# A change to a kernel

A Trainium2 kernel in Tile. Each change is traced through the code before it is run; then its result is given, and at the end why.

## The inputs

From the reference program:

~~~python
D_MODEL = 1024
BATCH = 1
SEQ = 1024
DEPTH = 1
PLE_DIM = 256
WIDTH_A = 1024
CONV_A = 3
WIDTH_B = 1024
CONV_B = 31
N_GROUPS = 4
EXPERTS_PER_GROUP = 8
N_EXPERTS = N_GROUPS * EXPERTS_PER_GROUP
TOP_K_IN_GROUP = 2
D_EXPERT = 512
ROW_BLOCK = 128
EPS = 1e-6
IN_COLS = 3 * WIDTH_A + 2 * WIDTH_B + 2 * D_MODEL
kernel_name = "hybrid_conv_conformer_hiermoe_ple"
_drawn_inputs = setup_inputs
def setup_inputs(seed: int = 0) -> dict:
    key = jax.random.key(seed)
    ks = jax.random.split(key, 32)
    n = lambda k, shape, s: jax.random.normal(k, shape, jnp.float32) * s
    L, D = DEPTH, D_MODEL
    return {
        "x": n(ks[0], (BATCH, SEQ, D), 1.0),
        "p": n(ks[1], (DEPTH, BATCH, SEQ, PLE_DIM), 1.0),
        "mix_norm_g": 1.0 + n(ks[2], (L, D), 0.02),
        "w_in": n(ks[3], (L, D, IN_COLS), D ** -0.5),
        "conv_a_w": n(ks[4], (L, CONV_A, WIDTH_A), CONV_A ** -0.5),
        "w_out_a": n(ks[5], (L, WIDTH_A, D), WIDTH_A ** -0.5),
        "conv_b_w": n(ks[6], (L, CONV_B, WIDTH_B), CONV_B ** -0.5),
        "conv_b_b": n(ks[7], (L, WIDTH_B), 0.02),
        "ln_b_g": 1.0 + n(ks[8], (L, WIDTH_B), 0.02),
        "ln_b_b": n(ks[9], (L, WIDTH_B), 0.02),
        "w_out_b": n(ks[10], (L, WIDTH_B, D), WIDTH_B ** -0.5),
        "b_gate": n(ks[11], (L, 2 * D), 0.02),
        "w_o": n(ks[12], (L, D, D), D ** -0.5),
        "ffn_norm_g": 1.0 + n(ks[13], (L, D), 0.02),
        "w_router_group": n(ks[14], (L, D, N_GROUPS), D ** -0.5),
        "b_router_group": n(ks[15], (L, N_GROUPS), 0.01),
        "w_router_expert": n(ks[16], (L, D, N_EXPERTS), D ** -0.5),
        "b_router_expert": n(ks[17], (L, N_EXPERTS), 0.01),
        "w_exp_gate": n(ks[18], (L, N_EXPERTS, D, D_EXPERT), D ** -0.5),
        "w_exp_up": n(ks[19], (L, N_EXPERTS, D, D_EXPERT), D ** -0.5),
        "w_exp_down": n(ks[20], (L, N_EXPERTS, D_EXPERT, D), D_EXPERT ** -0.5),
        "ple_norm_g": 1.0 + n(ks[21], (L, D), 0.02),
        "w_ple_gate": n(ks[22], (L, D, D), D ** -0.5),
        "w_ple_proj": n(ks[23], (L, PLE_DIM, D), PLE_DIM ** -0.5),
        "final_norm_g": 1.0 + n(ks[24], (D,), 0.02),
    }
def setup_inputs(seed=0):
    import zlib
    import numpy as np
    out = dict(_drawn_inputs(seed))
    spreads = {}
    factors = {'conv_b_b': 3.19,
     'ln_b_g': 4.443,
     'ln_b_b': 10.896,
     'b_gate': 4.237,
     'b_router_group': 64.0,
     'b_router_expert': 20.176,
     'ple_norm_g': 64.0,
     'final_norm_g': 8.122,
     'ffn_norm_g': 3.361}
    for name, (base, spread) in spreads.items():
        noise = np.random.default_rng([zlib.crc32(name.encode()), seed]).standard_normal(out[name].shape)
        drawn = base * np.exp(spread * noise) if base else spread * noise
        out[name] = __import__('jax').numpy.asarray(drawn.astype(out[name].dtype))
    for name, factor in factors.items():
        out[name] = (out[name] * factor).astype(out[name].dtype)
    return out
~~~

## The kernel

This version passes the check below. Parts that the changes do not touch are left out, as marked.

~~~python
from contextlib import ExitStack
import concourse.bass as bass
import concourse.tile as tile
from concourse import mybir
from concourse.bass_primitives_rust import RegisterHandles
from concourse._compat import with_exitstack
from concourse.expressions_rust import RuntimeValue
from concourse.masks import make_identity
F32 = mybir.dt.float32
F32R = mybir.dt.float32r
BF16 = mybir.dt.bfloat16
I32 = mybir.dt.int32
U32 = mybir.dt.uint32
AF = mybir.ActivationFunctionType
OP = mybir.AluOpType
AX = mybir.AxisListType
PSUM = bass.MemoryType.PSUM
DRAM = bass.MemoryType.DRAM
T = 1024
D = 1024
NT = 8
KT = 8
KB = 31
NE = 32
DE = 512
CAP = 1024
EPS = 1e-6
# ... lines 28 to 35 stand in the diff
AHEAD = 5
PASSES = ((0, 0), (0, 1), (1, 0))
PARTS = 4
RETIRE = 42
SIZES = (18, 19, 21, 22)
A0, A1, A2, B1, B2, B3 = range(6)
KINDS = {
    "L": (((32, A0),),),
    "N": (((64, A0),),),
    "S": (((64, A0), (32, B1)),),
    "M": (((128, A0),),),
    "X": (((128, A0), (32, A1)),),
    "B": (((128, A0), (128, A1)),),
    "A": (((64, A2),), ((32, B3),), ((128, A0), (128, A1))),
}
FIXED = 3
SLOTS = "NLLLNSNSNBLXNLMLALLNBNLLNMLLNLSL"
UNITS = [(s, blocks) for s, k in enumerate(SLOTS) for blocks in KINDS[k]]
ROWS = [sum(r for blocks in KINDS[k] for r, _ in blocks) for k in SLOTS]
BY_SIZE = sorted(range(FIXED, 32), key=lambda s: -ROWS[s])
@with_exitstack
def layer_kernel(ctx: ExitStack, tc: tile.TileContext, A, out, dbg=None):
    nc = tc.nc
    w_in = A["w_in"][0]
    dram = ctx.enter_context(tc.tile_pool(name="dram", bufs=1, space=DRAM))
    const = ctx.enter_context(tc.tile_pool(name="const", bufs=1))
    pairs = ctx.enter_context(ExitStack())
    psum = pairs.enter_context(tc.tile_pool(name="psum", bufs=1, space=PSUM))
    u_dram = dram.tile([8, 128, T], F32, name="u_dram")
    mixa_dram = dram.tile([8, 128, T], F32, name="mixa_dram")
    gb_dram = dram.tile([8, 128, T], F32, name="gb_dram")
    x2_dram = dram.tile([T, D], F32, name="x2_dram")
    h2_dram = dram.tile([T, D], F32, name="h2_dram")
    y_dram = dram.tile([2 * T, D], F32, name="y_dram")
    table = dram.tile([NE * CAP, 2], I32, name="table")
    def tpsum():
        return psum.tile([128, 512], F32, name="tp", bufs=2)
    def mpsum():
        return psum.tile([128, 2, 512], F32, name="mm", bufs=3)
    def flat(t):
        return t.rearrange("p a b -> p (a b)")
    def row_bcast(src, pool, name, eng):
        t = pool.tile([128, D], F32, name=name, bufs=1)
        eng.dma_start(t, bass.AP(tensor=src.tensor, offset=src.offset, ap=[[0, 128], [1, D]]))
        return t
    def split(h, l, src):
        nc.scalar.activation(h, src, AF.Copy)
        nc.vector.tensor_tensor(l, src, h.bitcast(F32), op=OP.subtract)
    def rstd_of(dst, ms):
        nc.gpsimd.tensor_scalar(dst, ms, EPS, None, op0=OP.add)
        nc.gpsimd.tensor_tensor(dst, dst, mhalf[:, :dst.shape[1]], op=OP.pow)
    def transpose4(src, o0, step=128, tp=None):
        tp = tpsum() if tp is None else tp
        for k in range(4):
            nc.tensor.transpose(tp[:, k * 128:(k + 1) * 128], src[:, o0 + k * step:o0 + k * step + 128], ident)
        return tp.rearrange("p (k t) -> p k t", k=4)
    ident = const.tile([128, 128], F32, name="ident")
    make_identity(nc, ident)
    mhalf = const.tile([128, 8], F32, name="mhalf")
    nc.gpsimd.memset(mhalf, -0.5)
    ones_col = const.tile([128, 1], F32, name="ones_col")
    nc.vector.memset(ones_col, 1.0)
    NV = 7
    V_MG, V_CB, V_LG, V_LB, V_GA, V_GB, V_PG = range(NV)
    gcol = const.tile([128, 8], F32, name="gcol")
    def vec(i, k):
        return vecs[:, i * 8 + k:i * 8 + k + 1]
    wtok = const.tile([128, NT, 2], F32, name="wtok")
    slots = const.tile([1, 2, NE], I32, name="slots")
    idx0 = const.tile([128, 2], I32, name="idx0")
    idxf = const.tile([128, 6, FIXED, 2], I32, name="idxf")
    idx = const.tile([128, 6, NE, 2], I32, name="idx")
    place = const.tile([NE, NE], F32, name="place")
    cap_row = const.tile([1, NE], F32, name="cap_row")
    srow = const.tile([1, 2, NE], F32, name="srow")
    iota_s = const.tile([1, NE], F32, name="iota_s")
    ovi = const.tile([1, 2 * NOV + 1], I32, name="ovi")
    const.tile([128, 104], F32, name="pad")
    big = ctx.enter_context(tc.tile_pool(name="big", bufs=1))
    mix = ctx.enter_context(ExitStack())
# ... lines 116 to 145 left out
    with tc.tile_pool(name="s0", bufs=1, side="right") as s0:
# ... lines 147 to 150 left out
        xs, first = [], []
        for tb in range(NT):
            if tb == 4:
                first = [wchunk(w_in, (4 - i) * D, load_only=True) for i in range(2)]
            xt = s0.tile([128, D], F32, name=f"xt{tb}")
            nc.sync.dma_start(xt, A["x"][0, tb * 128:(tb + 1) * 128, :])
            xs.append(xt)
# ... lines 158 to 162 left out
        def norm_rows(hf):
            for tb in range(hf * 4, hf * 4 + 4):
# ... lines 165 to 169 left out
                rs = s0.tile([128, 1], F32, name="rs", bufs=4)
                rstd_of(rs, ss)
                nc.vector.tensor_scalar(xs[tb], xs[tb], rs, None, op0=OP.mult)
        def hT_rows(hf, ks):
            cols = slice(hf * 512, (hf + 1) * 512)
            for k in ks:
# ... lines 176 to 178 left out
                nc.scalar.activation(hT[0][k][:, cols], tp, AF.Copy, scale=vec(V_MG, k))
                nc.vector.scalar_tensor_tensor(hT[1][k][:, cols], tp, vec(V_MG, k), hT[0][k][:, cols].bitcast(F32),
                                               op0=OP.mult, op1=OP.subtract)
        fps = []
        with tc.manual_schedule(engines={mybir.EngineType.Pool, mybir.EngineType.DVE, mybir.EngineType.Activation}):
# ... lines 184 to 189 left out
            split(*first[0])
            fps += [mpsum() for _ in range(2)]
            hT_rows(0, range(2))
            split(*first[1])
            hT_rows(0, range(2, KT))
            nc.vector.tensor_copy(gcol, vecs[:, V_PG * 8:V_PG * 8 + 8])
            for i in range(2):
                proj_half(first[i], fps[i], hT, 0)
# ... lines 198 to 203 left out
    for i in range(2):
        proj_half(first[i], fps[i], hT, 1)
# ... lines 206 to 285 left out
    nc.gpsimd.memset(idx[64:, 5], OOB)
    acum = rt.tile([128, NE], BF16, name="acum")
    nc.gpsimd.memset(acum, 0.0)
    with tc.tile_pool(name="s2", bufs=2) as s2:
# ... lines 290 to 309 left out
            return b
        def u_tile(cb):
            ut = s2.tile([128, T], F32, name="ut", bufs=2)
            nc.scalar.dma_start(ut, u_dram[cb])
            return ut
        def branch_a(ob):
            g = gate(5 * D, V_GA, ob)
            pa = proj(A["w_out_a"][0], ob * 128, Y)
            ma = s2.tile([128, T], F32, name="ma")
            nc.vector.tensor_tensor(ma, pa, g, op=OP.mult)
            nc.gpsimd.dma_start(mixa_dram[ob], ma)
        stat = s2.tile([128, T], F32, name="stat", bufs=1)
        for ob in range(4):
            branch_a(ob)
        for cb in range(0, 8):
            ut = u_tile(cb)
            if cb == 0:
                nc.scalar.activation(stat, ut, AF.Copy)
            else:
                nc.vector.tensor_tensor(stat, stat, ut, op=OP.add)
        mub = token_bcast(token_stat(stat, "mu"), "mub")
        for ob in range(4, 8):
            branch_a(ob)
        for cb in range(8):
            ut = u_tile(cb)
            nc.vector.tensor_tensor(ut, ut, mub, op=OP.subtract)
            if cb == 0:
                nc.scalar.activation(stat, ut, AF.Square)
            else:
                nc.scalar.activation(ut, ut, AF.Square)
                nc.vector.tensor_tensor(stat, stat, ut, op=OP.add)
        rs = token_stat(stat, "var")
        rstd_of(rs, rs)
        rsb = token_bcast(rs, "rsb")
        for ob in range(8):
            g = gate(6 * D, V_GB, ob)
            nc.gpsimd.dma_start(gb_dram[ob], g)
        S = Y
        for cb in range(8):
            ut = u_tile(cb)
            nc.vector.tensor_tensor(ut, ut, mub, op=OP.subtract)
            nc.vector.tensor_tensor(ut, ut, rsb, op=OP.mult)
            nc.scalar.activation(ut, ut, AF.Silu, scale=vec(V_LG, cb), bias=vec(V_LB, cb))
            split(S[0][cb], S[1][cb], ut)
        M = [a.rearrange("p (i k t) -> p i k t", i=2, k=KT) for a in bufA]
        for ob in range(8):
            pb = proj(A["w_out_b"][0], ob * 128, S)
            ma = s2.tile([128, T], F32, name="ma")
            nc.scalar.dma_start(ma, mixa_dram[ob])
            g = s2.tile([128, T], F32, name="g")
            nc.scalar.dma_start(g, gb_dram[ob])
            nc.vector.tensor_tensor(g, pb, g, op=OP.mult)
            nc.vector.tensor_tensor(ma, ma, g, op=OP.add)
            for tb in range(NT):
                split(M[tb][:, 0, ob], M[tb][:, 1, ob], ma[:, tb * 128:(tb + 1) * 128])
    E = mybir.EngineType
    hand = ctx.enter_context(ExitStack())
    hand.enter_context(tc.manual_schedule(engines={E.PE, E.Activation, E.DVE, E.SP}))
    WO = Y
    for k in range(KT):
        raw = wrawp.tile([128, D], F32, name="wraw")
        nc.sync.dma_start(raw, A["w_o"][0, k * 128:(k + 1) * 128, :])
        split(WO[0][k], WO[1][k], raw)
    front.close()
    mpw = ctx.enter_context(tc.tile_pool(name="mpw", bufs=1))
    s4 = mix.enter_context(tc.tile_pool(name="s4", bufs=2))
    s4x = mix.enter_context(tc.tile_pool(name="s4x", bufs=3))
    gf = row_bcast(A["ffn_norm_g"][0], s4, "gf", nc.sync)
    scat = []
    def mm_units(act, w, nk, done, halves=False):
        ps, units = [], []
        def unit(k, i, a, b, hf):
            if not ps or halves and (k, i) == (0, 0):
                ps.append(mpsum())
            nc.tensor.matmul(ps[-1][:, hf], act(a, k), w(b, k)[:, hf * 512:(hf + 1) * 512],
                             start=(k == 0 and i == 0), stop=(k == nk - 1 and i == 2))
            if (k, i) == (nk - 1, 2) and (halves or hf == 1):
                done(ps[-1], hf) if halves else done(ps[-1])
        order = [(k, i, hf) for k in range(nk) for i in range(3) for hf in range(2)]
        if halves:
# ... lines 390 to 396 stand in the diff
        for u in units:
            while due and due[0][0] <= clock[0]:
                due.pop(0)[1]()
            u()
            clock[0] += 1
    def later(n, f):
        due.append((clock[0] + n, f))
        due.sort(key=lambda t: t[0])
    def stats():
        return [s4.tile([128, n], F32, name=i, bufs=2) for i, n in (("ss", 2), ("rs", 1))]
    def square(x2, cols, ss):
        nc.scalar.activation(s4.tile([128, D], BF16, name="sq", bufs=1)[:, cols], x2[:, cols], AF.Square, scale=ROOT,
                             accum_out=ss)
    def rows_done(tb, ps):
        x2 = xin.pop(tb)
        nc.vector.tensor_tensor(x2, flat(ps), x2, op=OP.add)
        x2_store(tb, x2)
        ss, rs = stats()
        square(x2, slice(0, D), ss[:, 0:1])
        rstd_of(rs, ss[:, 0:1])
        R = {"h2T": s4.tile([128, KT, 128], F32, name="h2T", bufs=1)}
        at = (8, 18, 33)
        later(at[0], lambda: (route_transpose(x2, R, 0), route_transpose(x2, R, 4), h2_store(tb, x2, rs)))
        later(at[1], lambda: route_logits(tpsum(), R, range(KT)))
        later(at[1] + .1, lambda: route_top(tb, rs, R))
        later(at[2], lambda: route_rank(tb, R))
        later(at[2] + .1, lambda: route_weights(tb, R))
        for f in on_rows.get(tb, ()):
            f()
    def last_rows(tb):
        x2, R = xin.pop(tb), {}
        ss, rs = stats()
        def half_done(ps, hf):
            cols = slice(hf * 512, hf * 512 + 512)
            nc.vector.tensor_tensor(x2[:, cols], ps[:, hf], x2[:, cols], op=OP.add)
            square(x2, cols, ss[:, hf:hf + 1])
            if hf == 0:
                nc.gpsimd.tensor_scalar(ss[:, 0:1], ss[:, 0:1], EPS, None, op0=OP.add)
                later(12, lambda: R.update(h2T=s4.tile([128, KT, 128], F32, name="h2T", bufs=1)))
                later(12.1, lambda: route_transpose(x2, R, 0))
                later(18, lambda: route_logits(mpsum()[:, 0], R, range(4)))
            else:
# ... lines 439 to 455 stand in the diff
        tp, h2T = transpose4(x2, k0 * 128), R["h2T"]
        n = 2 if split else 4
# ... lines 458 to 467 stand in the diff
            nc.tensor.matmul(tp[:, :40], R["h2T"][:, k, :], wr[:, k, :], start=(k == 0), stop=(k == KT - 1))
    def route_top(tb, rs, R):
        lg = s4.tile([128, 40], F32, name="lg")
        nc.vector.scalar_tensor_tensor(lg, R["lg"][:, :40], rs, br, op0=OP.mult, op1=OP.add)
        gm = s4.tile([128, 8], F32, name="gm8")
        nc.vector.max(gm, lg[:, :8])
        gi = s4.tile([128, 8], U32, name="gi8")
        nc.vector.max_index(gi, gm, lg[:, :8])
        sm = s4.tile([128, 8], F32, name="sm")
        nc.vector.tensor_copy(sm[:, 0:1], gi[:, 0:1])
        pen = s4.tile([128, 4], F32, name="pen")
        nc.vector.tensor_scalar(pen, iota_e[:, :4], sm[:, 0:1], -1.0e30, op0=OP.not_equal, op1=OP.mult)
        sel = s4.tile([128, 4, 8], F32, name="sel")
        nc.vector.tensor_tensor(sel, lg[:, 8:40].rearrange("p (g e) -> p g e", g=4),
                                pen[:, :, None].to_broadcast([128, 4, 8]), op=OP.add)
        sel = sel.rearrange("p g e -> p (g e)")
        em = s4.tile([128, 8], F32, name="em8")
        nc.vector.max(em, sel)
        ei = s4.tile([128, 8], U32, name="ei8")
        nc.vector.max_index(ei, em, sel)
        ef = s4.tile([128, 2], F32, name="ef")
        nc.vector.tensor_copy(ef, ei[:, 0:2])
        oh = s4.tile([128, 2, NE], F32, name="oh")
        for k in range(2):
            nc.vector.tensor_scalar(oh[:, k], iota_e, ef[:, k:k + 1], None, op0=OP.is_equal)
        a = s4.tile([128, NE], BF16, name="a")
        nc.vector.tensor_tensor(a, oh[:, 0], oh[:, 1], op=OP.add)
        R.update(oh=oh, a=a, ef=ef, sm=sm, gm=gm, em=em, x=lg)
    def route_weights(tb, R):
        sm, gm, em, lg = (R[i] for i in ("sm", "gm", "em", "x"))
        nc.vector.tensor_scalar(sm[:, 1:2], gm[:, 0:1], -1.0, None, op0=OP.mult)
        nc.vector.tensor_tensor(sm[:, 2:3], em[:, 1:2], em[:, 0:1], op=OP.subtract)
        eg = s4.tile([128, 8], F32, name="eg")
        nc.scalar.activation(eg[:, :4], lg[:, :4], AF.Exp, bias=sm[:, 1:2], accum_out=sm[:, 3:4])
        nc.scalar.activation(sm[:, 4:5], sm[:, 2:3], AF.Exp)
        nc.vector.tensor_scalar(sm[:, 5:6], sm[:, 4:5], 1.0, sm[:, 3:4], op0=OP.add, op1=OP.mult)
        nc.vector.reciprocal(wtok[:, tb, 0:1], sm[:, 5:6])
        nc.vector.tensor_tensor(wtok[:, tb, 1:2], wtok[:, tb, 0:1], sm[:, 4:5], op=OP.mult)
    def place_firsts(tb, oh, tp):
        rk = s4.tile([128, 2], F32, name="rk")
        nc.vector.tensor_copy(rk[:, 0:1], tp[:, 0:1])
        nc.vector.tensor_tensor(rk[:, 1:2], oh[:, 0, 0:1], oh[:, 1, 0:1], op=OP.add)
        at = s4.tile([128, 64], F32, name="at")
        nc.vector.tensor_scalar(at, iota_r, rk[:, 0:1], rk[:, 1:2], op0=OP.is_equal, op1=OP.mult)
        nc.vector.scalar_tensor_tensor(payf[:, tb, 1:2], oh[:, 1, 0:1], float(T), payf[:, tb, 1:2],
                                       op0=OP.mult, op1=OP.add)
        if tb == NT - 1:
            place_sum(tb, at)
        else:
            later(9, lambda: place_sum(tb, at))
    def place_sum(tb, at):
        tp = tpsum()[:64, :2]
        nc.tensor.matmul(tp, at, payf[:, tb], start=True, stop=True)
        if tb == 0:
            nc.vector.tensor_copy(firsts, tp)
        elif tb < NT - 1:
            nc.vector.tensor_tensor(firsts, firsts, tp, op=OP.add)
        else:
            nc.vector.scalar_tensor_tensor(idx0[:64], tp, float(OOB), firsts, op0=OP.add, op1=OP.add)
            first.append(gather(XG[0][:ROWS[0]], idx0[:ROWS[0]]))
    def route_rank(tb, R):
        oh, a, ef = R["oh"], R["a"], R["ef"]
        tp = tpsum()
        nc.tensor.matmul(tp[:, :NE], tri, a, start=True, stop=False)
        nc.tensor.matmul(tp[:, :NE], ones_b, acum, start=False, stop=True)
        place_firsts(tb, oh, tp)
        pos = s4.tile([128, 2], F32, name="pos")
        scr = s4.tile([128, NE], F32, name="scr")
        for k in range(2):
            nc.vector.scalar_tensor_tensor(scr, tp[:, :NE], 1.0, oh[:, k], op0=OP.mult, op1=OP.mult,
                                           accum_out=pos[:, k:k + 1])
        dst = s4.tile([128, 2], I32, name="dst")
        nc.vector.scalar_tensor_tensor(dst, pos, float(NE), ef, op0=OP.mult, op1=OP.add)
        for k in range(2):
            st = nc.gpsimd.indirect_dma_start(
                out=table, out_offset=bass.IndirectOffsetOnAxis(ap=dst[:, k:k + 1], axis=0),
                in_=pay[:, tb, k, :], in_offset=None)
            for o in scat:
                tc.declare_no_dep(st.ins, o.ins, reason="each assignment has a row of its own")
            scat.append(st)
# ... lines 548 to 561 left out
        nc.vector.tensor_scalar(place, rank_row, col[:, 2:3], None, op0=OP.is_equal)
        return col
    def slot_rows(col):
        tp = tpsum()
        nc.tensor.matmul(tp[0:1, :NE], col[:, 1:2], place, start=True, stop=True)
        nc.tensor.matmul(tp[0:1, NE:2 * NE], e_col, place, start=True, stop=True)
        nc.vector.tensor_copy(slots.rearrange("p i s -> p (i s)"), tp[0:1, :2 * NE])
        nc.vector.tensor_copy(srow.rearrange("p i s -> p (i s)"), tp[0:1, :2 * NE])
    tv = table.rearrange("(c e) j -> c e j", e=NE)
    tiles = {}
    def tile_of(name, dt=F32):
        if tiles.get(name, (None, None))[1] is not dt:
            tiles[name] = ((mpw if name[0] in "cd" else big).tile([128, 2048], dt, name=name), dt)
        return tiles[name][0]
    XP = (mybir.EngineType.SP,)
    ORDER = list(range(6 * NE + 4))
    free = ["c0", "d0", "d1"] + [f"a{i}" for i in range(7)] + [f"b{i}" for i in range(8)] + ["a7"]
    held, loads = {}, []
    def chunk_src(c, e):
        if isinstance(e, int) and e == NE:
            return A["w_ple_gate"][0, c * 256:(c + 1) * 256, :]
        nk = 4 if c < 4 else 2
        name, r0 = (("w_exp_gate", "w_exp_up")[c % 2], (c // 2) * 512) if c < 4 else ("w_exp_down", (c - 4) * 256)
        if isinstance(e, int):
            return A[name][0, e, r0:r0 + nk * 128, :]
        w = A[name][0].rearrange("e r n -> (e r) n")
        return w[bass.ds(e * (w.shape[0] // NE) + r0, nk * 128), :]
    def load_raw(raw, src, nk):
        return nc.sync.dma_start(raw.rearrange("p (k n) -> p k n", k=nk), src.rearrange("(k p) n -> p k n", p=128))
    ids = {**{e: e for e in range(FIXED)}, NE: NE}
    def load(n=1, after=None, last=6 * NE):
        for _ in range(n):
            if free and ORDER and free[0][0] == "d" and ORDER[0] >= RETIRE:
                free.pop(0)
            if not free or not ORDER or ORDER[0] >= last:
                return
            q = ORDER.pop(0)
            c, s = q % 6, q // 6
            if s not in ids:
                ids[s] = nc.values_load(slots[:, 1, s:s + 1], engines=XP, min_val=0, max_val=NE - 1)
            held[q] = free.pop(0)
            ld = load_raw(tile_of(held[q]), chunk_src(c, ids[s]), 4 if c < 4 and s < NE else 2)
            if after is None and len(loads) >= AHEAD:
                after = loads[-AHEAD]
            if after is not None:
                tc.add_manual_dep(ld.ins, after.ins.name,
                                  mybir.DependencyInfo(mybir.DependencyClass.Sync, mybir.DependencyReason.DATA),
                                  reason="few loads under way at once, for the gathers' sake")
                after = None
            loads.append(ld)
    gone = set()
    def release(q):
        if q not in gone:
            gone.add(q)
            free.append(held[q])
    def wpart(q):
        return tile_of(held[q]).rearrange("p (k n) -> p k n", k=4 if q % 6 < 4 and q < 6 * NE else 2)
    xg2 = mpw.tile([128, D], F32, name="xg2")
    XG = [tile_of("c2")[:, :D], tile_of("c2")[:, D:], xg2]
    nc.gpsimd.memset(tile_of("c2"), 0.0)
    nc.gpsimd.memset(xg2, 0.0)
    def gather(xg, ix):
        return nc.gpsimd.indirect_dma_start(out=xg, out_offset=None, in_=h2_dram,
                                            in_offset=bass.IndirectOffsetOnAxis(ap=ix[:, 0:1], axis=0),
                                            bounds_check=T - 1, oob_is_err=False)
    n = []
    def sizes_load(e):
        v = nc.values_load(slots[:, 0, e:e + 1], engines=(E.Pool,), min_val=0, max_val=T)
        n.append(v)
    def on(v, *engines):
        regs = v.val
        return RuntimeValue.of_register_unchecked(RegisterHandles([regs[g] for g in engines]), min_val=0, max_val=T)
    first = []
    for i in range(NT):
        on_rows[i] = [lambda i=i: load(0 if i == NT - 1 else 1 if i else 4)]
    def x_in(tb):
        if tb < NT:
            xin[tb] = s4x.tile([128, D], F32, name="x2")
            nc.sync.dma_start(xin[tb], A["x"][0, tb * 128:(tb + 1) * 128, :])
    x_in(0)
# ... lines 642 to 668 stand in the diff
    pairs.close()
    banks = ctx.enter_context(tc.tile_pool(name="banks", bufs=1, space=PSUM))
    def bank(name):
        return banks.tile([128, 512], F32, name=name)
    mp = ctx.enter_context(tc.tile_pool(name="mp", bufs=1))
    def xtile(dt=F32):
        return mp.tile([128, 2048], dt, name="xt", bufs=3)
    hids = [mp.tile([128, 512], F32, name=f"hid{j}") for j in range(2)]
    for _ in range(3):
        xtile()
    ys = mp.tile([128, 2 * D], F32, name="ys")
    ix2 = mp.tile([128, 2], I32, name="ix2")
    novp = mp.tile([1, 1], I32, name="novp")
    ov_s = mp.tile([1, 4, NOV], F32, name="ov_s")
    nb = mp.tile([1, 1, NE], F32, name="nb")
    cums = [mp.tile([1, NE], F32, name=f"cum{i}") for i in range(2)]
    ysc, freeb, nxt = [], ["p0", "p1", "p2", "p3", "p4"], {"xg": 0, "y": 0, "hid": 0, "part": 0}
    def turn(what):
        nxt[what] += 1
        return nxt[what] - 1
    def scatter(y, ix):
        st = nc.gpsimd.indirect_dma_start(out=y_dram, out_offset=bass.IndirectOffsetOnAxis(ap=ix[:, 1:2], axis=0),
                                          in_=y, in_offset=None, bounds_check=2 * T - 1, oob_is_err=False)
        for o in ysc:
            tc.declare_no_dep(st.ins, o.ins, reason="each assignment has a row of its own")
        ysc.append(st)
    def pose(xg, xt, r, names=("x0", "x1"), by=(nc.vector.tensor_copy, nc.scalar.copy)):
        per = min(512 // r, KT)
        for i in range(KT // per):
            tp = bank(names[i])[:, :per * r]
            for k in range(per):
                nc.tensor.transpose(tp[:, k * r:(k + 1) * r], xg[:r, (i * per + k) * 128:(i * per + k + 1) * 128],
                                    ident[:r, :r])
            by[i](xt[:, i * per:(i + 1) * per], tp.rearrange("p (k t) -> p k t", k=per))
    def pose_parts(xg, xt):
        for i in range(2):
            tp = bank(("x0", "x1")[i])
            for k in range(4):
                nc.tensor.transpose(tp[:, k * 128:(k + 1) * 128], xg[:, (i * 4 + k) * 128:(i * 4 + k + 1) * 128], ident)
            split(xt[:, 0, i * 4:i * 4 + 4], xt[:, 1, i * 4:i * 4 + 4], tp.rearrange("p (k t) -> p k t", k=4))
    class Parts:
        def __init__(self, q):
            self.q, self.at, self.parts = q, 0, {}
        def raw(self, n):
            if n < 16:
                return wpart(self.q + n // 8 * 2 + n % 2)[:, n // 2 % 4]
            n -= 16
            return wpart(self.q + 4 + n // 4)[:, n // 2 % 2, n % 2 * 512:(n % 2 + 1) * 512]
        def ahead(self, n):
            while self.at < min(n, 24):
                i = turn("part") % PARTS
                h, l = (tile_of(t, F32R)[:, i * 512:(i + 1) * 512] for t in ("d0", "d1"))
                split(h, l, self.raw(self.at))
                self.parts[self.at] = h, l
                self.at += 1
        def get(self, n, limit):
            self.ahead(min(n + PARTS, limit))
            return self.parts.pop(n)
    class Wide:
        r = 128
        def __init__(self, x, ix, q):
            self.x, self.ix, self.q = x.rearrange("p (a k t) -> p a k t", a=2, k=KT), ix, q
            self.hT = x[:, :D].rearrange("p (a f t) -> p a f t", a=2, f=4)
            self.names = [freeb.pop(0) for _ in range(2)]
            self.b = [bank(i) for i in self.names]
            self.h = hids[turn("hid") % 2]
        def mm(self, o, x, w, first, last):
            for i, (a, b) in enumerate(PASSES):
                nc.tensor.matmul(o, x[a], w[b], start=first and i == 0, stop=last and i == 2)
        def gate_up(self, k, j, w):
            self.mm(self.b[j], [self.x[:, a, k] for a in range(2)], w, k == 0, k == KT - 1)
        def act(self):
            nc.scalar.activation(self.h, self.b[0], AF.Silu)
            nc.vector.tensor_tensor(self.h, self.b[1], self.h, op=OP.mult)
        def hpose(self):
            tp = bank("h")
            for f in range(4):
                nc.tensor.transpose(tp[:, f * 128:(f + 1) * 128], self.h[:, f * 128:(f + 1) * 128], ident)
            split(self.hT[:, 0], self.hT[:, 1], tp.rearrange("p (f t) -> p f t", f=4))
        def down(self, f, c, w):
# ... lines 749 to 751 left out
        def store(self):
            i = turn("y") % 2
            y = ys[:, i * D:(i + 1) * D]
            nc.scalar.copy(y[:, :512], self.d[0])
# ... lines 756 to 758 left out
    class Rows:
# ... lines 760 to 807 left out
        def store(self):
# ... lines 809 to 814 left out
            for c, d in enumerate(self.d):
                (nc.scalar.copy if c < len(self.d) // 2 else nc.vector.tensor_copy)(self.y[:, c * n:(c + 1) * n], d)
# ... lines 817 to 838 left out
    def places(e, r, b):
        if (e, b) == (0, A0):
            return idx0[:r]
        return (idxf if e < FIXED else idx)[:r, b, e]
# ... lines 843 to 848 left out
    def sizes0():
# ... lines 850 to 861 left out
        cum_of.append(cum)
# ... lines 863 to 885 left out
    def gathers(u):
# ... lines 887 to 890 left out
        for r, b in bs:
# ... lines 892 to 897 left out
            blocks[u].append([r, xg, None, places(e, r, b), 6 * e])
    def poses(u, *by):
        if u < len(UNITS):
            t = None
            for b in blocks[u]:
                r = b[0]
                if r == 128:
                    b[2] = xtile(F32R)
                    pose_parts(b[1], b[2].rearrange("p (a k t) -> p a k t", a=2, k=KT))
                    continue
                if t is None:
                    t, at, h = xtile(), 0, 2048
                h -= 512
                b[2] = t[:, at:at + KT * r].rearrange("p (k t) -> p k t", k=KT), t[:, h:h + 512]
                at += KT * r
                pose(b[1], b[2][0], r, ("x0", "x1"), *by)
# ... lines 914 to 940 left out
            for b in ws:
                b.down(n // 2, n % 2, w)
    tails = []
    def half(i):
        return tails[i // 2][:, (i % 2) * D:(i % 2 + 1) * D]
    def gl():
        return half(2)
    def x3_of(tb):
        return half((0, 1, 3, 4, 5)[tb % 5])
    def bcast_load(t, src):
        nc.sync.dma_start(t, bass.AP(tensor=src.tensor, offset=src.offset, ap=[[0, 128], [1, D]]))
    def x_load(tb):
        nc.sync.dma_start(x3_of(tb), x2_dram[tb * 128:(tb + 1) * 128, :])
    GW = {}
    def gate_split(c):
        raw = wpart(6 * NE + c)
        GW[c] = [tile_of(free.pop(0), F32R).rearrange("p (k n) -> p k n", k=2) for _ in range(2)]
        h, l = GW[c]
        for k in range(2):
            g = gcol[:, 2 * c + k:2 * c + k + 1]
            nc.scalar.activation(h[:, k], raw[:, k], AF.Copy, scale=g)
            nc.vector.scalar_tensor_tensor(l[:, k], raw[:, k], g, h[:, k].bitcast(F32), op0=OP.mult, op1=OP.subtract)
    wp, PT = {}, []
    def take():
        return tile_of(free.pop(0))
    def p_load():
        wp["w"], wp["p"] = take(), take()
        load_raw(wp["w"], A["w_ple_proj"][0], 2)
        nc.sync.dma_start(wp["p"].rearrange("p (b n) -> p b n", b=NT), A["p"][0, 0].rearrange("(b p) n -> p b n", p=128))
    def p_pose(k):
        for b in (0, 4):
            o = wp["pT"][:, k * T + b * 128:k * T + b * 128 + 512]
            tp = transpose4(wp["p"], b * 256 + k * 128, 256, tp=bank(("x0", "x1")[b // 4]))
            nc.vector.tensor_copy(o.rearrange("p (k t) -> p k t", k=4), tp)
    def p_rows(tb, names=("x0", "x1")):
        if len(PT) <= tb:
            pt_take()
        pT, w = (wp[i].rearrange("p (k n) -> p k n", k=2) for i in ("pT", "w"))
        ps = [bank(i) for i in names]
        for k in range(2):
            for hf in range(2):
                nc.tensor.matmul(ps[hf], pT[:, k, tb * 128:(tb + 1) * 128], w[:, k, hf * 512:(hf + 1) * 512],
                                 start=(k == 0), stop=(k == 1))
        nc.scalar.copy(PT[tb][:, :512], ps[0])
        nc.vector.tensor_copy(PT[tb][:, 512:], ps[1])
    def pt_take():
        t = take()
        PT.extend((t[:, :D], t[:, D:]))
    def p_take(i):
        if i == 0:
            p_load()
        elif i == 1:
            wp["pT"] = take()
        elif 3 <= i < 11 - PLATE and i % 2:
            pt_take()
    def p_step(i):
        if i in (2, 3):
            p_pose(i - 2)
        elif 4 <= i < 12 - PLATE:
            p_rows(i - 4)
    def p_free(t):
        free.append(next(k for k, v in tiles.items() if v[0] is wp[t]))
    def p_release(i):
        for at, t in ((3, "p"), (11 - PLATE, "pT"), (11 - PLATE, "w")):
            if i == at and (t == "p" or not PLATE):
                p_free(t)
    idx_f = ys[:, 1536:1920].rearrange("p (j c e) -> p j c e", j=6, c=2)
    idx_fT = ys[:, :1536].rearrange("p (j t) -> p j t", j=12)[:NE]
    def idx_posed():
        f = idx_f.rearrange("p j c e -> p (j c) e")
        for i in range(3):
            tp = bank(("p2", "p3", "p4")[i])
            for j in range(4):
                nc.tensor.transpose(tp[:NE, j * 128:(j + 1) * 128], f[:, 4 * i + j], ident)
            nc.vector.tensor_copy(idx_fT[:, 4 * i:4 * i + 4], tp[:NE].rearrange("p (j t) -> p j t", j=4))
    def idx_placed():
        tp = bank("h")
        for i in range(12):
            nc.tensor.matmul(tp[:, i * NE:(i + 1) * NE], idx_fT[:, i], place, start=True, stop=True)
        nc.vector.tensor_copy(idx.rearrange("p j s c -> p j c s"),
# ... lines 1021 to 1031 stand in the diff
    idx_posed()
    idx_placed()
    poses(1)
    for u, (e, _) in enumerate(UNITS):
        first, last = (UNITS[u + i][0] != e if 0 <= u + i < len(UNITS) else True for i in (-1, 1))
        if first and e + 4 < NE:
            sizes_load(e + 4)
        if first and e == NE - 4:
            nov = nc.values_load(ovi[0:1, 2 * NOV:], engines=(E.PE, E.Activation, E.DVE, E.SP), min_val=0, max_val=NOV)
        gathers(u + 3)
        start(u + 1)
        if blocks[u][0].r < 128:
            ahead(u + 1, PARTS)
        if u:
            gate_up(u, range(4, 8))
        if last:
            for c in range(4):
                release(6 * e + c)
            load(4)
        for b in blocks[u]:
            b.act()
        gate_up(u + 1, range(3), 7)
        for i, b in enumerate(blocks[u]):
            b.hpose()
            if i == 0:
                gate_up(u + 1, (3,), 9)
        if first and e in SIZES:
            sizes(SIZES.index(e))
        if u + 2 < len(UNITS) and UNITS[u + 1][0] != UNITS[u + 2][0]:
            for c in range(2):
                release(6 * UNITS[u + 1][0] + c)
            load(2)
        if last:
            p_step(e - PROJ)
        down(u)
        for b in blocks[u]:
            b.store()
        poses(u + 2)
        if last:
            release(6 * e + 4)
            release(6 * e + 5)
            p_take(e - PROJ)
            p_release(e - PROJ)
            if e == NE - 3:
                tails = [tile_of("c2")]
                nc.sync.dma_start(x3_of(0), x2_dram[:128, :])
            load(6)
        if e == NE - 2:
            load(2, last=6 * NE + 4)
    nc.vector.tensor_copy(novp, ovi[0:1, 2 * NOV:])
    novp = nc.values_load(novp, engines=(E.Pool,), min_val=0, max_val=NOV)
    nov = RuntimeValue.of_register_unchecked(
        RegisterHandles([nov.val[g] for g in (E.PE, E.Activation, E.DVE, E.SP)] + [novp.val[E.Pool]]),
        min_val=0, max_val=NOV)
    XE, xe = ys[:, :D], xtile()
    xe_t, he_t = xe[:, :D].rearrange("p (k t) -> p k t", k=KT), xe[:, D:D + 512]
    own = {"y": XE}
    with tc.If(nov > 0):
        with ExitStack() as ifs:
            for i in range(NOV):
                if i:
                    ifs.enter_context(tc.If(nov > i))
                eo = nc.values_load(ovi[0:1, i:i + 1], engines=XP, min_val=0, max_val=NE - 1)
                ro = nc.values_load(ovi[0:1, NOV + i:NOV + i + 1], engines=XP, min_val=0, max_val=CAP - 128)
                nc.sync.dma_start(ix2, tv[bass.ds(ro, 128), bass.ds(eo, 1), :].rearrange("p e j -> p (e j)"))
                nc.gpsimd.memset(XE, 0.0)
                gather(XE, ix2)
                pose(XE, xe_t, 128)
                for c in range(6):
                    load_raw(tile_of(held[6 * NE - 6 + c]), chunk_src(c, eo), 4 if c < 4 else 2)
                Rows(128, xe_t, he_t, ix2, 6 * NE - 6, own).run()
    for c in range(2):
        gate_split(c)
    for i in range(PLATE):
        p_rows(NT - PLATE + i, (("x0", "x1"), ("p2", "p3"), ("h", "p4"))[i])
    if PLATE:
        p_free("pT")
        p_free("w")
    tails += [ys, xtile(), take()]
    sg, junk = half(6), half(7)
# ... lines 1112 to 1116 left out
    def y_load(tb, parts=FULL):
        for cols in parts:
            for k in range(2):
                nc.sync.dma_start(y_of(tb, k)[:, cols], y_dram[k * T + tb * 128:k * T + (tb + 1) * 128, cols])
    def square(dst, src, ss):
        nc.scalar.activation(dst, src, AF.Square, scale=ROOT, accum_out=ss)
    def combine(tb, cols=FULL[0]):
        x3 = x3_of(tb)[:, cols]
        for k in range(2):
            nc.vector.scalar_tensor_tensor(x3, y_of(tb, k)[:, cols], wtok[:, tb, k:k + 1], x3,
                                           op0=OP.mult, op1=OP.add)
        if dbg is not None and "x3" in dbg:
            nc.gpsimd.dma_start(dbg["x3"][tb * 128:(tb + 1) * 128, cols], x3)
# ... lines 1130 to 1139 left out
    def gate_mm(tb, ps, ks, hfs=range(2)):
# ... lines 1141 to 1145 left out
    def gate_out(tb, ps, hfs=range(2)):
        cols = slice(hfs[0] * 512, hfs[-1] * 512 + 512)
        x3, pt = x3_of(tb)[:, cols], PT[tb][:, cols]
        for hf in hfs:
            nc.scalar.activation(sg[:, hf * 512:(hf + 1) * 512], ps[hf], AF.Sigmoid, scale=rsn[tb])
        nc.vector.tensor_tensor(pt, pt, sg[:, cols], op=OP.mult)
# ... lines 1152 to 1154 left out
    load(2, last=6 * NE + 4)
    nc.sync.dma_start(x3_of(1), x2_dram[128:256, :])
# ... lines 1157 to 1170 left out
    for tb in range(NT - 1):
        if prev:
            x3, pt = gate_out(tb - 1, prev)
            ss, rs = small_tile("ssf"), small_tile("rsf")
            square(sg, x3, ss)
            rstd_of(rs, ss)
# ... lines 1177 to 1186 left out
        if prev:
            nc.vector.scalar_tensor_tensor(pt, x3, rs, gl(), op0=OP.mult, op1=OP.mult)
# ... lines 1189 to 1195 left out
    tb = NT - 1
# ... lines 1197 to 1202 left out
    ss, rs = small_tile("ssl", 3), small_tile("rsl")
# ... lines 1204 to 1221 left out
    rstd_of(rs, ss[:, 0:1])
    rows = slice(tb * 128, (tb + 1) * 128)
    nc.scalar.activation(pt[:, :512], x3[:, :512], AF.Copy, scale=rs)
    nc.sync.dma_start(out[0, rows, :512], pt[:, :512])
    nc.vector.tensor_scalar(pt[:, 512:], x3[:, 512:], rs, None, op0=OP.mult)
# ... lines 1227 to 1245 left out
~~~

## The check

Each version is built for the chip and then run in the instruction-level simulator with its race detector on. The run must end, and the outputs must be finite and agree with the reference within bounds. A version can fail by a data race, a semaphore race, a deadlock, NaN or inf, wrong values, a read of memory that it has not written, or a refusal by the build. The simulator fills memory that was never written with NaN and refuses most reads of bytes that still belong to an earlier tile. Tile gives a tile its slot at its first write; tiles of one tag take their slots in the order in which the code first writes them, while other ready work may be reordered; a deadlock over slots is found when the kernel is built.

## Change 1, to the kernel above

~~~diff
--- before.py
+++ after.py
@@ -28,8 +28,7 @@
 ROOT = D ** -0.5
 OOB = 1 << 20
 NOV = 30
-HOLE = (0, 1)
-LAST = (8, 20, 32)
+LAST = 20
 PROJ = 16
 CUT = 7
 PLATE = 2
@@ -390,7 +389,7 @@
             order.sort(key=lambda t: t[2])
         return [lambda k=k, i=i, hf=hf: unit(k, i, *PASSES[i], hf) for k, i, hf in order]
     xin = {}
-    on_rows, last = {}, []
+    on_rows = {}
     due = []
     clock = [0]
     def tick(units):
@@ -439,17 +438,16 @@
                 nc.gpsimd.tensor_tensor(rs, ss[:, 0:1], ss[:, 1:2], op=OP.add)
                 nc.gpsimd.tensor_tensor(rs, rs, mhalf[:, 0:1], op=OP.pow)
                 route_transpose(x2, R, 4, split=True)
-                h2_store(tb, x2, rs)
+                h2_store(tb, x2, rs, nc.scalar)
+                x2_store(tb, x2, nc.scalar)
                 route_logits(None, R, range(4, KT))
-                load(HOLE[1])
                 route_top(tb, rs, R)
                 route_rank(tb, R)
                 route_weights(tb, R)
-                last.append(lambda: x2_store(tb, x2))
         return half_done
-    def x2_store(tb, x2):
+    def x2_store(tb, x2, eng=nc.sync):
         cols = slice(tb * 128, (tb + 1) * 128)
-        nc.sync.dma_start(x2_dram[cols, :], x2)
+        eng.dma_start(x2_dram[cols, :], x2)
         if dbg is not None and "x2" in dbg:
             nc.sync.dma_start(dbg["x2"][cols, :], x2)
     def route_transpose(x2, R, k0, split=False):
@@ -458,10 +456,10 @@
         nc.scalar.activation(h2T[:, k0:k0 + n, :], tp[:, :n], AF.Copy)
         if split:
             nc.vector.tensor_copy(h2T[:, k0 + n:k0 + 4, :], tp[:, n:])
-    def h2_store(tb, x2, rs):
+    def h2_store(tb, x2, rs, eng=nc.sync):
         h2 = s4.tile([128, D], F32, name="h2", bufs=1)
         nc.vector.scalar_tensor_tensor(h2, x2, rs, gf, op0=OP.mult, op1=OP.mult)
-        nc.sync.dma_start(h2_dram[tb * 128:(tb + 1) * 128, :], h2)
+        eng.dma_start(h2_dram[tb * 128:(tb + 1) * 128, :], h2)
     def route_logits(tp, R, ks):
         tp = R.setdefault("lg", tp)
         for k in ks:
@@ -642,27 +640,23 @@
     for tb in range(NT):
         x_in(tb + 1)
         if tb == NT - 1:
-            for i in LAST:
-                later(i, load)
+            later(LAST, lambda: load(9))
         if tb == NT - 1:
             tick(mm_units(lambda a, k: M[tb][:, a, k], lambda b, k: WO[b][k], KT, last_rows(tb), halves=True))
         else:
             tick(mm_units(lambda a, k: M[tb][:, a, k], lambda b, k: WO[b][k], KT,
                           lambda ps, tb=tb: rows_done(tb, ps)))
     def first_rows():
-        nc.sync.dma_start(idx[:, :3], tv[:384].rearrange("(j p) e c -> p j e c", p=128))
-        nc.sync.dma_start(idx[:, 3:5], tv[64:320].rearrange("(j p) e c -> p j e c", p=128))
-        nc.sync.dma_start(idx[:64, 5], tv[320:384])
+        nc.scalar.dma_start(idx[:, :3], tv[:384].rearrange("(j p) e c -> p j e c", p=128))
+        nc.scalar.dma_start(idx[:, 3:5], tv[64:320].rearrange("(j p) e c -> p j e c", p=128))
+        nc.scalar.dma_start(idx[:64, 5], tv[320:384])
         nc.gpsimd.tensor_copy(idxf[:, 0], idx[:, 0, :FIXED])
         for i in range(1, FIXED):
             gather(XG[i][:ROWS[i]], idxf[:ROWS[i], 0, i])
         nc.gpsimd.tensor_copy(idxf[:, 1:], idx[:, 1:, :FIXED])
     assert not due
-    load(1, first[0])
-    load(HOLE[0])
     slot_rows(counts())
     first_rows()
-    last[0]()
     load()
     nc.scalar.activation(s4.tile([128, 24], F32, name="warm", bufs=1)[:, :1], mhalf[:, 0:1], AF.Silu)
     mix.close()
@@ -1021,11 +1015,11 @@
                               tp[:, :12 * NE].rearrange("p (j c s) -> p j c s", j=6, c=2))
     for e in range(3):
         gathers(e)
-    nc.vector.tensor_copy(idx_f, idx.rearrange("p j e c -> p j c e"))
     load(17)
-    poses(0, (nc.scalar.copy, nc.vector.tensor_copy))
+    poses(0, (nc.vector.tensor_copy, nc.vector.tensor_copy))
     start(0)
     gate_up(0, range(4))
+    nc.vector.tensor_copy(idx_f, idx.rearrange("p j e c -> p j c e"))
     for e in range(4):
         sizes_load(e)
     gate_up(0, range(4, KT))
~~~

### Trace

1. Hunks in order.
   - Constants: `HOLE` goes, and `LAST` becomes 20.
   - `on_rows, last = {}, []` loses `last`.
   - `half_done`: `h2_store` and `x2_store` of the last block go to the scalar queue. `load(HOLE[1])` and the deferred `last` entry go.
   - `x2_store` and `h2_store` gain `eng`. They touch DRAM `x2_dram` and `h2_dram` and SBUF tags `x2` and `h2`.
   - Row loop: three deferred `load` calls become `later(LAST, lambda: load(9))`. This touches `free`, `ORDER`, `ids` and tiles `b0`..`b7` and `a7`.
   - `first_rows`: three reads of `table` into `idx` move to the scalar queue.
   - `load(1, first[0])`, `load(HOLE[0])` and `last[0]()` go.
   - Tail: the `idx_f` copy moves below `gate_up(0, range(4))`, and `poses(0, ...)` uses vector copies twice.

2. Removed names. `HOLE` was used in `load(HOLE[1])` and `load(HOLE[0])`, and both are removed. `last` as a list was used in `last.append` and `last[0]()`, and both are removed. The later `last` in the unit loop is a local flag with its own assignment. `LAST` is an integer and is no longer iterated. `first` still gets its entry in `place_sum`; only the extra edge to `first[0]` is dropped. Names are consistent in the printed lines.

3. Scalar-queue stores. `eng.dma_start(h2_dram[...], h2)` comes after the vector write of `h2`. The gathers read `h2_dram`, a Tile DRAM tile, so the tracked write-to-read dependency gives a semaphore wait whatever the issuer. The Trainium skill's DMA page says that DMAs issued from SP and ACT share engines and are not ordered without a completion wait. Here the dependency, and not the queue, supplies that wait. `x2_store` reads the same `x2` tile after both half additions. The `x2_dram` reads come much later, in `x3_of` loads, and are tracked. No fault there.

4. Does `first(...)` on tb 7 gather before the tb 7 `h2` store? In `half_done` the store call precedes `route_rank`, which calls `place_sum` and then `gather`. Program order is kept.

5. Load count before the last block. `on_rows[i]` is 4 for i=0, 1 for i=1..6 and 0 for i=7. Block 7 goes through `last_rows`, whose printed lines do not call `on_rows`. So 4 + 6 = 10 loads are made, q=0..9. `free` starts as `c0 d0 d1` (3), `a0`..`a6` (7), `b0`..`b7` (8) and `a7` (1), 19 names in all. The ten loads take `c0 d0 d1 a0..a6`, and 9 names remain.

6. The deferred call. At tb=7 it is due 20 units into a tick of 8 x 3 x 2 = 48 units, ordered by half. So it runs inside the first half of 24 units, before `half_done` of either half. `load(9)` loops nine times:
   - trip 1: q=10, c=4, s=1, tile `b0`; `ids[1]` exists.
   - trip 5: q=14, c=2, s=2, tile `b4`; `ids[2]` exists.
   - trip 8: q=17, c=5, s=2, tile `b7`; `ids[2]` exists.
   - trip 9: q=18, c=0, s=3, tile `a7`.

   The guards do not stop trip 9: `free` still holds `a7`, `ORDER[0]` is 18 < 192, and the retire test needs a `d` name.

7. Does trip 9 need a slot number? `ids` is `{e: e for e in range(FIXED)}` plus `NE`, so its keys are 0, 1, 2 and 32. Key 3 is missing, so the line `ids[s] = nc.values_load(slots[:, 1, s:s + 1], engines=XP, ...)` runs. It emits a read of `slots[0, 1, 3]` by SP.

8. Who writes `slots` before that? The printed writer is in `slot_rows`: `nc.vector.tensor_copy(slots.rearrange(...), tp[0:1, :2 * NE])`. `slot_rows(counts())` is called after the row loop and after `assert not due`. The read is therefore traced before the write. Tile derives dependencies from the order of the code, so this pair becomes a write after a read and never a wait for the data. Under `manual_schedule` with SP included, SP's read also stays at its place. The expert placed in slot 3 depends on counts of all 1024 tokens, which do not exist at unit 20 of block 7. An earlier fill of `slots` in left-out lines is not visible; none would give the right expert.

9. Was this so before? The older count is 10 + 3 (units 8, 20, 32) + 1 (`HOLE[1]`) + 1 + 0 = 15 ahead of `slot_rows`, q=0..14, all s <= 2. Then `load()` gives q=15, and `load(17)` takes q=16..18 from the last three names. q=18 then followed `slot_rows`. The jump from 15 to 19 loads crosses the boundary of 18 fixed-slot chunks by exactly one.

10. Overwriting `b0`..`b7` and `a7` during block 7. If these hold `WO` and `M[7]` (the allocation lines are left out), the new tile waits for every accessor of the old one, later matmuls included. Those loads would hold SP until PE reaches the last units. PE's units need `mpsum` slots and vector work; in `half_done` the only printed SP issue is the optional `dbg` dump. The two stores went to the scalar queue, so no cycle through SP shows.

11. `first_rows` on the scalar queue. The `table` scatters come earlier in code and are tracked, and `idx` is then read by Pool `tensor_copy` after a tracked write. The `idx[64:, 5]` memset covers other partitions. Each order rests on a tracked dependency.

12. Tail. The `idx_f` copy still precedes `idx_posed()`, which reads it. `ys` partitions and shapes are unchanged. `poses` with two vector copies reads PSUM banks `x0` and `x1` and writes SBUF as F32, legal for that engine.

13. Weighing. The stores, table reads and copy moves close on tracked dependencies. The certain fault, independent of schedule, is the ninth trip of `load(9)`, which reads `slots` before its only printed writer. The expected first failure is a read of never-written memory, seen either at the register load or by a bounds check on the garbage index. If a hidden fill existed, slot 3 would instead load chunk 0 of a fixed expert and give wrong values. The build's slot handling might also report the unwritten tile as a deadlock, which is less likely.

Verdict before the run: it reads memory that it has not written, or goes out of bounds (chance of passing: 4 in 100).

### Result

The version read memory that it had not written, or went out of bounds.

~~~text
RuntimeError: Attempt to read data for sbuf tensor slots_81 (id: 11) accessed memory that's uninitialized
~~~

## Trying a fix

Steps 6 to 9 found it: the message's `slots_81` is the tile `slots`, read by the ninth trip of `load(9)` for q=18, slot 3, before `slot_rows` writes it. The repair must end the early batch at q=17; the `load()` after `first_rows()` then takes q=18.

~~~diff
--- before.py
+++ after.py
@@ -641,5 +641,5 @@
         x_in(tb + 1)
         if tb == NT - 1:
-            later(LAST, lambda: load(9))
+            later(LAST, lambda: load(8))
         if tb == NT - 1:
             tick(mm_units(lambda a, k: M[tb][:, a, k], lambda b, k: WO[b][k], KT, last_rows(tb), halves=True))
~~~

Ten earlier loads plus eight reach q=17, so every early chunk has a fixed slot in `ids`. The existing `load()` takes q=18 into `a7` after `slot_rows`, and `load(17)` then finds `free` empty. The remaining risk is a fault the first one hid: SP waiting on `b0` to `b7` during block 7, or the moved stores and copies. Block 7's later stores use the scalar queue, so no cycle shows in the printed code. Chance of passing: 90 in 100.

The patched version passed the check.

The run confirms the order in the simulator; the patched version was not run on a chip. Ending the batch at `load(8)` cures the fault. It gives up only the early load of q=18, which now follows `slot_rows`; the other eight stay merged. `load(9, last=6 * FIXED)` would be another way to stop at the same chunk (not run). The moved stores, reads and copies passed together, and none was tested alone.

## Why change 1 failed

A value must be written before it is read, and a read traced ahead of its only writer gets no dependency that waits for it. The rule rests on the code and the message. Before the change, 15 loads ran ahead of `slot_rows`, which kept them all within the fixed slots. By the code a chip would be harmed too: SP would take a stale number as an expert, and `ids[3]` would keep it for all of that slot's chunks (not run).

The trace in hindsight. The forecast was right. Steps 5 to 8 decided it and hold. A detail of step 12 is false: it says that `poses(0, ...)` reads PSUM banks `x0` and `x1`. Unit 0 is a single block of 64 rows, so `per` is 8 in `pose`, and only bank `x0` and the first of the two copies are used. The verdict does not rest on it. Step 10 rested on a guess about who holds `b0` to `b7` and `a7`, whose allocations are left out. Step 8 left a hidden fill of `slots` open, and the message excludes it. The patched version passes, which settles in the simulator the questions left over the moved stores, the eight `b` tiles, the `table` reads and the moved copy; for `a7` taken that early it shows nothing.

To carry over. When loads are merged or moved ahead of the step that fills an index table, count the chunk numbers through to the last trip and check that none needs an index whose writer is traced later.
